# A change to a kernel

A Trainium2 kernel in Tile for eight cores. Each change is traced through the code before it is run; then its result is given, and at the end why.

## The inputs

From the reference program:

~~~python
D_MODEL = 1024
BATCH = 1
SEQ = 256
DEPTH = 2
GRID_W = 64
CTX_LEN = 256
M_HEADS = 4
M_HEAD_DIM = 128
M_WIDTH = M_HEADS * M_HEAD_DIM
M_CHUNK = 128
M_CONV = 5
MLA_HEADS = 8
MLA_Q_RANK = 256
MLA_KV_RANK = 128
MLA_NOPE = 64
MLA_ROPE = 32
MLA_V = 64
MLA_QK = MLA_NOPE + MLA_ROPE
G_HEADS = 8
G_KV_HEADS = 2
G_HEAD_DIM = 64
N_BRANCH = 3
BRANCH_W = 512
D_FF = 2816
Q_BLOCK = 128
ROPE_THETA = 10000.0
EPS = 1e-6
IN_SPLITS = (M_WIDTH, M_WIDTH, M_WIDTH, M_WIDTH, 4 * M_HEADS,
             MLA_Q_RANK, MLA_KV_RANK, MLA_ROPE,
             G_HEADS * G_HEAD_DIM, G_KV_HEADS * G_HEAD_DIM, G_KV_HEADS * G_HEAD_DIM,
             N_BRANCH * D_MODEL)
D_IN = sum(IN_SPLITS)
kernel_name = 'hybrid_mlstm_mla_gqa_prefix_block'
_drawn_inputs = setup_float32
def setup_float32(seed: int = 0) -> dict:
    key = jax.random.key(0)
    ks = jax.random.split(key, 24)
    f32 = jnp.float32
    D = D_MODEL
    def nrm(k, shape, scale):
        return jax.random.normal(k, shape, f32) * scale
    def gain(k, shape):
        return 1.0 + 0.02 * jax.random.normal(k, shape, f32)
    gk = jax.random.split(ks[8], 4)
    b_mgate = jnp.stack([
        nrm(gk[0], (DEPTH, M_HEADS), 0.1),
        jax.random.uniform(gk[1], (DEPTH, M_HEADS), f32, 3.0, 6.0),
        nrm(gk[2], (DEPTH, M_HEADS), 0.1),
        jax.random.uniform(gk[3], (DEPTH, M_HEADS), f32, 3.0, 6.0),
    ], axis=1)
    return {
        'x': nrm(ks[0], (BATCH, SEQ, D), 1.0),
        'c': nrm(ks[1], (BATCH, D), 1.0),
        'ctx': nrm(ks[2], (BATCH, CTX_LEN, D), 1.0),
        'c_ctx': nrm(ks[3], (D,), 1.0),
        'w_mod': nrm(ks[4], (DEPTH, D, 9 * D), 0.5 * D ** -0.5),
        'b_mod': nrm(ks[5], (DEPTH, 9 * D), 0.01),
        'g_norm': gain(ks[6], (DEPTH, 3, D)),
        'w_ffn_in': nrm(ks[7], (DEPTH, 2, D, 2 * D_FF), D ** -0.5),
        'w_ffn_out': nrm(ks[9], (DEPTH, 2, D_FF, D), D_FF ** -0.5),
        'w_in': nrm(ks[10], (DEPTH, D, D_IN), D ** -0.5),
        'b_mgate': b_mgate,
        'w_conv': nrm(ks[11], (DEPTH, M_CONV, 1, 2 * M_WIDTH), M_CONV ** -0.5),
        'g_mhead': gain(ks[12], (DEPTH, M_WIDTH)),
        'g_cq': gain(ks[13], (DEPTH, MLA_Q_RANK)),
        'g_ckv': gain(ks[14], (DEPTH, MLA_KV_RANK)),
        'w_uq': nrm(ks[15], (DEPTH, MLA_Q_RANK, MLA_HEADS * MLA_QK), MLA_Q_RANK ** -0.5),
        'w_ukv': nrm(ks[16], (DEPTH, MLA_KV_RANK, MLA_HEADS * (MLA_NOPE + MLA_V)), MLA_KV_RANK ** -0.5),
        'g_q_mla': gain(ks[17], (DEPTH, MLA_QK)),
        'g_k_mla': gain(ks[18], (DEPTH, MLA_QK)),
        'g_q_gqa': gain(ks[19], (DEPTH, G_HEAD_DIM)),
        'g_k_gqa': gain(ks[20], (DEPTH, G_HEAD_DIM)),
        'w_branch': nrm(ks[21], (DEPTH, N_BRANCH, BRANCH_W, D), BRANCH_W ** -0.5),
        'w_out': nrm(ks[22], (DEPTH, D, D), D ** -0.5),
    }
def setup_float32(seed=0):
    import zlib
    import numpy as np
    out = dict(_drawn_inputs(seed))
    spreads = {}
    factors = {'b_mod': 5.123,
     'g_norm': 8.0,
     'g_mhead': 44.571,
     'g_cq': 8.0,
     'g_ckv': 8.0,
     'g_q_mla': 8.0,
     'g_k_mla': 8.0,
     'g_q_gqa': 8.0,
     'g_k_gqa': 8.0}
    for name, (base, spread) in spreads.items():
        noise = np.random.default_rng([zlib.crc32(name.encode()), seed]).standard_normal(out[name].shape)
        drawn = base * np.exp(spread * noise) if base else spread * noise
        out[name] = __import__('jax').numpy.asarray(drawn.astype(out[name].dtype))
    for name, factor in factors.items():
        out[name] = (out[name] * factor).astype(out[name].dtype)
    return out
def setup_inputs():
    return {k: jnp.asarray(v).astype(jnp.bfloat16) for k, v in setup_float32(0).items()}
~~~

## The kernel

This version passes the check below. Parts that the changes do not touch are left out, as marked.

~~~python
import numpy as np
import concourse.bass as bass
from concourse import mybir
AF = mybir.ActivationFunctionType
ALU = mybir.AluOpType
AX = mybir.AxisListType
BF = mybir.dt.bfloat16
H = mybir.dt.float16
F32 = mybir.dt.float32
I32 = mybir.dt.int32
GRP = [list(range(8))]
EPS = 1e-6
ALL = ("core_a", "core_b", "hbm")
def input_shard_spec():
    return {
        "x": (None, ALL, None),
        "ctx": (None, ALL, None),
        "w_ffn_out": (None, None, ALL, None),
        "w_uq": (None, None, ALL),
        "w_ukv": (None, None, ALL),
        "w_branch": (None, None, None, ALL),
        "w_out": (None, ALL, None),
    }
def _tables():
# ... lines 25 to 29 left out
    def cs(inv):
        ang = np.concatenate([rows * inv, cols * inv], axis=-1)
        c, s = np.cos(ang), np.sin(ang)
        C = np.concatenate([c, c], -1)
        S = np.concatenate([-s, s], -1)
        return [a.reshape(2, 128, -1).transpose(1, 0, 2).reshape(128, -1) for a in (C, S)]
    i = np.arange(128)
    ident = np.eye(128)
    up = (i[:, None] <= i[None, :]).astype(np.float32)
    lo = (i[:, None] >= i[None, :]).astype(np.float32)
    gC, gS = cs(inv_g)
    mC, mS = cs(inv_m)
    const = np.concatenate([ident, up, lo, gC, gS, mC, mS], axis=1).astype(np.float32)
    mask = np.zeros((2, 128, 2, 2, 128), np.float32)
    for p in range(2):
        for j in range(2):
            s = 128 * j + i[:, None]
            q = 128 * p + i[None, :]
            mask[p, :, 0, j, :] = s <= q
            mask[p, :, 1, j, :] = s >= q
    return const, mask.reshape(2, 128, 512)
def kernel(tc, ins, outs):
    nc = tc.nc
    PE, SP = nc.tensor, nc.sync
    clk = dict(PE=25.8, V=25.8, A=25.8, G=25.8, t=25.8, last="PE", start=25.8, table="e")
    SWITCH = {AF.Ln: "l", AF.Exp: "e", AF.Tanh: "e"}
    def spend(e, cost):
        if e == "PE":
            s = max(clk["PE"], clk["start"])
        else:
            s = max(clk[e], clk["t"] + (0.2 if clk["last"] != e else 0.08))
        clk[e] = s + cost
        if e == "G" and 0.7 < cost < 0.75:
            return
        clk["t"] = max(clk["t"], clk[e]) if e == "PE" else clk[e]
        clk["last"] = e
    def size(ap):
        return int(np.prod(ap.shape[1:]))
    def half(*aps):
        return all(mybir.dt.size(x.dtype) == 2 and "PSUM" not in str(type(x.tensor)) for x in aps if hasattr(x, "dtype"))
    class Engine:
        def __init__(self, eng, name):
            self.eng, self.name = eng, name
        def __getattr__(self, op):
# ... lines 74 to 76 left out
            def call(*a, **k):
# ... lines 78 to 86 left out
                elif self.name == "A":
                    c = 0.05 + n * 0.00083
                    if op == "activation":
                        want = SWITCH.get(a[2])
                        if want and want != clk["table"]:
                            clk["table"] = want
                            c += 1.28
                else:
                    c = 0.05 + n * (0.0053 if op == "tensor_scalar" else 0.0021)
                    if len(a) > 3 and a[3] == ALU.pow:
                        c = 0.33 + 0.164 * n
                spend(self.name, c)
                return r
            return call
    V, A, G = Engine(nc.vector, "V"), Engine(nc.scalar, "A"), Engine(nc.gpsimd, "G")
    from contextlib import ExitStack
    es = ExitStack()
    with es:
        cst = es.enter_context(tc.sbuf_pool(name="cst", bufs=1))
        wm = es.enter_context(tc.sbuf_pool(name="wm", bufs=1))
        wf = es.enter_context(tc.sbuf_pool(name="wf", bufs=2))
        wi = es.enter_context(tc.sbuf_pool(name="wi", bufs=1))
        act = es.enter_context(tc.sbuf_pool(name="act", bufs=2))
        act1 = es.enter_context(tc.sbuf_pool(name="act1", bufs=1))
        att = es.enter_context(tc.sbuf_pool(name="att", bufs=4))
        xch = es.enter_context(tc.sbuf_pool(name="xch", bufs=1))
        pools = [
            (96, es.enter_context(tc.sbuf_pool(name="t0", bufs=2)), None),
            (512, es.enter_context(tc.sbuf_pool(name="t512", bufs=8)), "t512"),
            (1024, es.enter_context(tc.sbuf_pool(name="t1k", bufs=6)), "t1k"),
            (2048, es.enter_context(tc.sbuf_pool(name="t2k", bufs=5)), "t2k"),
        ]
        class tmp:
            @staticmethod
            def tile(shape, dt, name):
                n = int(np.prod(shape[1:])) * mybir.dt.size(dt)
                for lim, pool, tag in pools:
                    if n <= lim:
                        return pool.tile(shape, dt, name=name, tag=tag or name)
                raise ValueError(name)
        psA = es.enter_context(tc.psum_pool(name="psA", bufs=6))
        psS = es.enter_context(tc.psum_pool(name="psS", bufs=2))
        def PA(shape, dt=F32):
            return psA.tile(shape, dt, name="pa", tag="pa")
        def PB(shape, dt=F32):
            return psA.tile(shape, dt, name="pa", tag="pa")
        def PS(shape, dt=F32):
            return psS.tile(shape, dt, name="pss", tag="pss")
        last = {}
        def TT(out, a, b, op):
            last["V"] = V.tensor_tensor(out, a, b, op)
        def STT(out, a, s, b, op0, op1):
            last["V"] = V.scalar_tensor_tensor(out, a, s, b, op0, op1)
        def TS(out, a, s1, s2, op0, op1=None):
            if op1 is None:
                V.tensor_scalar(out, a, s1, None, op0)
            else:
                V.tensor_scalar(out, a, s1, s2, op0, op1)
        ev = {}
        def mm(out, l, r, start, stop):
            n = size(r) * 0.00051 * (4 if r.dtype == F32 else 1)
            spend("PE", max(0.027, n))
            PE.matmul(out, l, r, start=start, stop=stop)
        def S(lat=0.0, needs=(), hold=0, want=1, **sets):
            return lat, needs, sets, hold, want
        def tr(out, i, ident_):
            spend("PE", 0.107)
            PE.transpose(out, i, ident_)
        def bcast(dst, src, stream, **kw):
            with tc.collective(replica_groups=GRP, shared_outs=[dst], sems=1, stream=stream) as cc:
                (s,) = cc.sems
                inc = cc.remote_dma_broadcast_einops(dst, src, remote_sem=s, **kw)
                cc.wait_inc(s, inc, acquire=[dst])
        def allgather(dst, src, stream):
            bcast(dst, src, stream, repeat="R p f -> S p R f")
        def gather_tok(dst, src, stream):
            bcast(dst[:].rearrange("p k (r t) -> p k r t", r=8), src[:], stream, repeat="R p k t -> S p k R t")
        def alltoall(dst, src, stream):
            bcast(dst, src, stream, rearrange="R p S f -> S p R f")
        def rsqrt(v, shape, nm):
            y = tmp.tile(shape, F32, name="rq_y" + nm)
            G.tensor_tensor(y[:], v, nhalf[0 : shape[0], 0 : shape[1]], ALU.pow)
            return y[:]
        DC, DR = mybir.DependencyClass, mybir.DependencyReason
        bulk = []
        pace = [900 << 10]
        def load(out, in_, depth=None):
            i = SP.dma_start(out=out, in_=in_)
            n = int(np.prod(out.shape)) * mybir.dt.size(out.dtype)
            depth = pace[0] if depth is None else depth
            if depth:
                fly = 0
                for e, m in reversed(bulk):
                    fly += m
                    if fly > depth:
                        tc.add_manual_dep(i.ins, e, mybir.DependencyInfo(DC.Sync, DR.DATA), reason="paced load")
                        break
            bulk.append((i.ins.name, n))
# ... lines 185 to 193 left out
        NT = tab_np.shape[1]
        pg = G.partition_id()
        p_g = pg % 2
        p_p = PE.partition_id() % 2
        xt = [tmp.tile([32, 1024], BF, name="xt%d" % s) for s in range(2)]
        cv = cst.tile([128, 2, 8], BF, name="cv")
        SP.dma_start(out=cv[:, 0, :], in_=ins["c_ctx"][:].rearrange("(p k) -> p k", k=8))
        A.dma_start(out=cv[:, 1, :], in_=ins["c"][0, :].rearrange("(p k) -> p k", k=8))
        wm01 = wm.tile([128, 8, 256], BF, name="wm01")
# ... lines 203 to 207 left out
        tab = cst.tile([128, NT], F32, name="tab")
# ... lines 209 to 211 left out
        prow = cst.tile([48, 128], BF, name="prow")
        SP.dma_start(out=prow[:], in_=ins["g_norm"][:].rearrange("l n (t c) -> (l n t) c", c=128))
        brow = cst.tile([72, 2, 128], BF, name="brow")
        SP.dma_start(out=brow[:], in_=ins["b_mod"][:].rearrange("l (t c) -> t l c", c=128))
        def load_ffn(l, f, depth=None):
            w1 = wf.tile([128, 8, 2, 352], BF, name="w1")
            w2 = wf.tile([128, 3, 1024], BF, name="w2")
# ... lines 219 to 237 left out
        idb = cst.tile([128, 128], BF, name="idb")
        V.tensor_copy(idb[:], ident)
        idh = cst.tile([128, 128], H, name="idh")
        V.tensor_copy(idh[:], ident)
        onesf = cst.tile([128, 128], F32, name="onesf")
        V.memset(onesf[:], 1.0)
        nhalf = cst.tile([128, 4], F32, name="nhalf")
        V.memset(nhalf[:], -0.5)
        def bconst(val, nm):
            t = cst.tile([128, 128], BF, name=nm)
            V.memset(t[:], val)
            return t
# ... lines 250 to 252 left out
        wm28 = wm.tile([128, 8, 1152], BF, name="wmb", tag="wmb")
# ... lines 254 to 258 left out
        sv = cst.tile([128, 8, 2], H, name="sv")
        thc = cst.tile([128, 2, 8], F32, name="thc")
# ... lines 261 to 263 left out
        for s in range(2):
            ps = PS([128, 8, 32], BF)
            for k in range(8):
                PE.transpose(ps[:, k, :], xt[s][:, 128 * k : 128 * k + 128], idb[0:32, 0:32])
            xs = cst.tile([128, 8, 32], F32, name="x%d" % s)
            V.tensor_copy(xs[:], ps[:])
            x.append(xs)
        def mod_mm(wt, n, nm):
            ps = PS([128, n, 2])
            for i in range(n):
                for k in range(8):
                    mm(ps[:, i, :], wt(k, i), sv[:, k, :], k == 0, k == 7)
            o = cst.tile([128, n * 2], F32, name="mo" + nm)
            TS(o[:], ps[:].rearrange("p i s -> p (i s)"), 0.5, None, ALU.mult)
            d = cst.tile([128, 8, n * 2], F32, name="md" + nm)
            allgather(d[:], o[:], "m")
            return d
        mods = {}
        pt = PS([128, 48], BF)
        PE.transpose(pt[:], prow[:], idb[0:48, 0:48])
        par = cst.tile([128, 48], F32, name="par")
        V.tensor_copy(par[:], pt[:])
        ptb = PS([128, 2, 72], BF)
        for l in range(2):
            PE.transpose(ptb[:, l, :], brow[:, l, :], idb[0:72, 0:72])
        bT = cst.tile([128, 2, 72], F32, name="bT")
        V.tensor_copy(bT[:], ptb[:])
        def finish_mods(l, j0, j1, view):
            n = j1 - j0
            full = cst.tile([128, n, 8, 2], F32, name="mf%d_%d" % (l, j0))
# ... lines 294 to 299 left out
            for j in range(j0, j1):
                v = full[:, j - j0]
                if j % 3 == 1:
                    o = cst.tile([128, 8, 2], F32, name="mA%d_%d" % (l, j))
# ... lines 304 to 306 left out
                elif j % 3 == 2:
                    o = cst.tile([128, 8, 2], F32, name="mG%d_%d" % (l, j))
# ... lines 309 to 314 left out
        def small_params():
            load(tab[:, 128:NT], tab_d[:, 128:NT])
            prow2 = cst.tile([26, 128], BF, name="prow2")
# ... lines 318 to 324 left out
            gm_q = cst.tile([128, 2, 2, 96], BF, name="gmq")
            gg_q = cst.tile([128, 2, 2, 64], BF, name="ggq")
# ... lines 327 to 329 left out
            gmh = cst.tile([128, 2, 128], BF, name="gmh")
            load(gmh[:], ins["g_mhead"][:, bass.ds(h_sp * 128, 128)].unsqueeze(0).to_broadcast([128, 2, 128]))
            bgr = cst.tile([128, 2, 4, 4], BF, name="bgr")
            load(bgr[:], ins["b_mgate"][:].unsqueeze(0).to_broadcast([128, 2, 4, 4]))
            maskf = tmp.tile([128, 512], F32, name="maskf")
            load(maskf[:], mask_d[bass.ds(pid % 2, 1), :, :].rearrange("o p f -> p (o f)"))
            return prow2, gm_q, gg_q, gmh, bgr, maskf
        def small_compute(prow2, bgr, maskf):
            bg = cst.tile([128, 2, 4], F32, name="bg")
            V.tensor_copy(bg[:].rearrange("p l (g o) -> p (l g) o", o=1), bgr[:].rearrange("p l g h -> p (l g) h")[:, :, bass.ds(h_v, 1)])
            maskb = cst.tile([128, 2, 2, 128], H, name="maskb")
            V.tensor_copy(maskb[:].rearrange("p a b c -> p (a b c)"), maskf[:])
            pt2 = PS([128, 26], BF)
            PE.transpose(pt2[:], prow2[:], idb[0:26, 0:26])
            par2 = cst.tile([128, 26], F32, name="par2")
            V.tensor_copy(par2[:], pt2[:])
            return bg, maskb, par2
        def load_mixer(l):
            W = {}
            wqk = wi.tile([128, 8, 2, 128], BF, name="wqk")
            wt = wi.tile([128, 8, 324], BF, name="wt")
            wg16 = wi.tile([128, 8, 16], BF, name="wg16")
            wo = wi.tile([128, 8, 128], BF, name="wo")
            wgt = wi.tile([128, 8, 3, 128], BF, name="wgt")
            wl = wi.tile([128, 8, 416], BF, name="wl")
            wbm = wi.tile([128, 4, 128], BF, name="wbm")
            wbag = wi.tile([128, 8, 128], BF, name="wbag")
            wout = wi.tile([128, 1024], BF, name="wout")
            wuq = wi.tile([128, 2, 96], BF, name="wuq")
            wukv = wi.tile([128, 128], BF, name="wukv")
            def col(out, off, n):
                load(out, ins["w_in"][l, :, bass.ds(off, n)].rearrange("(k p) c -> p k c", p=128))
# ... lines 362 to 379 left out
            dg = wi.tile([128, 2, 5, 128], BF, name="dg")
            W.update(wqk=wqk, wt=wt, wo=wo, wgt=wgt, wl=wl, wbm=wbm, wbag=wbag, wout=wout, wuq=wuq, wukv=wukv, dg=dg, wg16=wg16)
            return W
        def prep_mixer(l, W):
            V.tensor_copy(
                W["wt"][:, :, 192:196].unsqueeze(3),
                W["wg16"][:].rearrange("p k (g h) -> p k g h", g=4)[:, :, :, bass.ds(h_v, 1)],
            )
            for qk in range(2):
                for j in range(5):
                    c = 6 + 10 * qk + 5 * l + j
                    TS(W["dg"][:, qk, j, :], idb[:], SC[2][:, c : c + 1], None, ALU.mult)
        SN = ("c", "l")
        SC = []
        def tok_rsqrt(ps, n, nm):
            v = tmp.tile([32, n], F32, name="nv" + nm)
            TS(v[:], ps, EPS, None, ALU.add)
            r = rsqrt(v[:], [32, n], nm)
            return r
        def tok_bcast(r, n):
            pb = PS([128, n, 32])
            for i in range(n):
                mm(pb[:, i, :], r[:, i : i + 1].to_broadcast([32, 128]), ident[0:32, 0:32], True, True)
            return pb
        def norm_gen(s, Aj, Bj, out, key):
            xs = x[s]
            sq = tmp.tile([128, 8, 32], BF, name="sq")
            A.activation(sq[:], xs[:], AF.Square, scale=1.0 / 32)
            xa = tmp.tile([128, 8, 32], F32, name="xa")
# ... lines 409 to 416 left out
            t = tmp.tile([128, 8, 32], F32, name="nt")
            TT(t[:], xa[:], pb[:].to_broadcast([128, 8, 32]), ALU.mult)
            h = act.tile([128, 8, 32], H, name="h" + SN[s])
            TT(h[:], t[:], Bj[:, :, s : s + 1].to_broadcast([128, 8, 32]), ALU.add)
            hall = xch.tile([128, 8, 256], H, name="hall" + SN[s])
# ... lines 422 to 424 left out
        def trans_gen(s, src, gate, nxt, out, key):
            dst = xch.tile([128, 8, 256], H, name="rs" + SN[s], tag="yag" + SN[s])
            alltoall(dst[:], src[s][:], SN[s])
            yield S(2.9, needs=["mods%d" % gate[0]] + (["mods%d" % nxt[0]] if nxt else []))
            ps = PS([128, 8, 32])
            for r in range(8):
                mm(ps[:].rearrange("p k t -> p (k t)"), idh[:], dst[:, r, :], r == 0, r == 7)
            t = tmp.tile([128, 8, 32], F32, name="ru")
            TT(t[:], ps[:], mods[gate][:, :, s : s + 1].to_broadcast([128, 8, 32]), ALU.mult)
            TT(x[s][:], x[s][:], t[:], ALU.add)
            if nxt:
                yield from norm_gen(s, mods[nxt[0], nxt[1] + 1], mods[nxt[0], nxt[1]], out, key)
        def out_proj(s, lhs, n_k, rhs, out, key, act_evac):
            src = act.tile([128, 8, 8, 32], H, name="osrc")
            for d2 in range(4):
                ps = PA([128, 2, 256])
                for e in range(2):
                    for k in range(n_k):
                        mm(ps[:, e, :], lhs(k, 2 * d2 + e), rhs(k), k == 0, k == n_k - 1)
                o = src[:, :, 2 * d2 : 2 * d2 + 2, :].rearrange("p r e t -> p e r t")
                i = ps[:].rearrange("p e (r t) -> p e r t", r=8)
                if d2 in act_evac:
                    A.copy(o, i)
                else:
                    V.tensor_copy(o, i)
                if d2 < 3:
                    yield S()
            out[s] = src[:].rearrange("p r k t -> p r (k t)")
            yield S(**{"src" + key: 0.0})
        def silu_gen(m, key):
            M, ps, u = UP[key, m]
            th = tmp.tile([128, 256], F32, name="fth")
            A.activation(th[0:M], ps[0:M, 0, :], AF.Tanh, scale=0.5)
            yield S(0.1, hold=1, want=0)
            t1 = tmp.tile([128, 256], F32, name="ft1")
            STT(t1[0:M], th[0:M], 1.0, ps[0:M, 0, :], ALU.add, ALU.mult)
            STT(u[0:M, m, :], t1[0:M], 1.0 / 32, ps[0:M, 1, :], ALU.mult, ALU.mult)
            yield S(**{"fu%s%d" % (key, m): 0.0})
        UP = {}
        def ffn_gen(s, h, w, out, key):
            hall = h[s][1]
            w1, w2 = w1w2[w]
            u = act.tile([128, 3, 256], H, name="u")
            for m in range(3):
                M = 128 if m < 2 else 96
                ps = PA([128, 2, 256])
                for ab in range(2):
# ... lines 472 to 479 left out
                    if ab == 0:
                        yield S(hold=1, want=0)
                UP[key, m] = (M, ps, u)
                yield S(needs=["fu%s%d" % (key, i) for i in range(3)] if m == 2 else [], **{"fb%s%d" % (key, m): 0.0})
            def lhs(k, d):
                M = 128 if k < 2 else 96
                return w2[0:M, k, 128 * d : 128 * d + 128]
            yield from out_proj(s, lhs, 3, lambda k: u[0 : (128 if k < 2 else 96), k, :], out, key, (0, 1, 3))
        def latents_gen(l, s, hs, W, lat):
            h = hs[s][0]
            ps = PS([128, 4, 32])
            for m in range(4):
                M = 128 if m < 3 else 32
                for k in range(8):
                    mm(ps[0:M, m, :], W["wl"][:, k, 128 * m : 128 * m + M], h[:, k, :], k == 0, k == 7)
            sq = tmp.tile([128, 3, 32], BF, name="lsq")
            A.activation(sq[:, 0:2], ps[:, 0:2, :], AF.Square, scale=1.0 / 16)
            A.activation(sq[:, 2], ps[:, 2, :], AF.Square, scale=128 ** -0.5)
            lr = tmp.tile([128, 3, 32], F32, name="lr")
            A.copy(lr[:], ps[:, 0:3, :])
            lt = act1.tile([128, 4, 32], H, name="lt" + SN[s])
# ... lines 501 to 503 left out
            p2 = PS([32, 2])
            mm(p2[:, 0:1], sq[:, 0, :], onb[:, 0:1], True, False)
            mm(p2[:, 0:1], sq[:, 1, :], onb[:, 0:1], False, True)
            mm(p2[:, 1:2], sq[:, 2, :], onb[:, 0:1], True, True)
            rt = tok_rsqrt(p2[:], 2, "l")
            yield S(0.1)
# ... lines 510 to 513 left out
            lall = xch.tile([128, 4, 256], H, name="lall" + SN[s])
            gather_tok(lall, lt, SN[s])
            lat[s] = lall
            yield S(**{"lall%d%d" % (l, s): 2.3})
        CQ = 0.25 * 128 ** -0.5
        def qk_gen(l, s, hs, W, queries, R):
            zp = act.tile([128, 2, 260], H, name="zp")
# ... lines 521 to 534 left out
            th = tmp.tile([128, 2, 256], F32, name="cth")
            A.activation(th[:, lo:2, :], pc[:, lo:2, :], AF.Tanh, scale=0.5)
            yield S(0.1, hold=1, want=0)
            kT = act1.tile([128, 256], H, name="kT" + SN[s])
            STT(kT[:], th[:, 1, :], 1.0, pc[:, 1, :], ALU.add, ALU.mult)
            R[s]["kT"] = kT
            if queries:
                qT = act1.tile([128, 128], H, name="qT" + SN[s])
# ... lines 543 to 545 left out
            yield S(**{"Q%d%d" % (l, s): 0.0})
        def tm_gen(l, s, hs, W, queries, R):
            v1 = act1.tile([128, 2, 129], H, name="v1" + SN[s])
            gv = act1.tile([128, 2, 64], H, name="gv" + SN[s])
            gt = act1.tile([128, 2, 4], F32, name="gt" + SN[s])
            V.memset(v1[:, :, 128:129], CQ)
            xn = act.tile([128, 2, 2, 64], F32, name="gxn")
            sq = tmp.tile([128, 2, 2, 64], F32, name="gsq")
            pts = []
            R[s].update(v1=v1, gv=gv, gt=gt)
            for t in range(2):
                pt_ = PA([128, 324])
                for k in range(8):
                    mm(pt_[:], hs[s][1][:, k, 128 * t : 128 * t + 128], W["wt"][:, k, :], k == 0, k == 7)
                A.activation(sq[:, t], pt_[:, 196:324].rearrange("p (a d) -> p a d", a=2), AF.Square, scale=0.125)
                TT(gt[:, t, :], pt_[:, 192:196], SC[0][:, l, :], ALU.add)
                A.activation(v1[:, t, 0:128], pt_[:, 0:128], AF.Copy, scale=CQ)
                V.tensor_copy(gv[:, t, :], pt_[:, 128:192])
                pts.append(pt_[:, 196:324])
                yield S(hold=1) if t == 0 else S(hold=2, want=0, **{"gt%d%d" % (l, s): 0.0})
            xb = yield from qk_norm(s, pts, sq, xn, gg_q[:, l], 64, 0, gC, gS, "g")
            yield S(0.1)
            R[s]["gq"], R[s]["gk"] = qk_T(s, xb, 64, "g", queries)
            yield S(**{"g%d%d" % (l, s): 0.0})
        def qk_norm(s, pts, sq, xn, gain, d, o, Ct, St, nm):
            vs = tmp.tile([128, 4], F32, name="gvs" + nm)
            V.tensor_reduce(vs[:], sq[:].rearrange("p t a d -> p (t a) d"), AX.X, ALU.add)
            v = tmp.tile([128, 4], F32, name="gvv" + nm)
            TS(v[:], vs[:], EPS, None, ALU.add)
            r = rsqrt(v[:], [128, 4], nm)
            yield S(0.1, hold=2, want=0)
            xb = act.tile([128, 2, 2, d], H, name=nm + "xb")
            dst = xb if s == 0 else xn
            for t in range(2):
                for a in range(2):
                    STT(dst[:, t, a, :], pts[t][:, d * a : d * a + d], r[:, 2 * t + a : 2 * t + a + 1], gain[:, a, :], ALU.mult, ALU.mult)
            n = d - o
            if s == 1:
                hf = n // 2
                t1 = tmp.tile([128, 2, 2, n], F32, name=nm + "r1")
                t2 = tmp.tile([128, 2, 2, n], F32, name=nm + "r2")
                for t in range(2):
                    Cb = Ct[:, t, :].unsqueeze(1).to_broadcast([128, 2, n])
                    TT(t1[:, t], xn[:, t, :, o:d], Cb, ALU.mult)
                    TT(t2[:, t, :, 0:hf], xn[:, t, :, o + hf : d], St[:, t, 0:hf].unsqueeze(1).to_broadcast([128, 2, hf]), ALU.mult)
                    TT(t2[:, t, :, hf:n], xn[:, t, :, o : o + hf], St[:, t, hf:n].unsqueeze(1).to_broadcast([128, 2, hf]), ALU.mult)
                TT(xb[:, :, :, o:d], t1[:], t2[:], ALU.add)
                if o:
                    A.copy(xb[:, :, :, 0:o], xn[:, :, :, 0:o])
            return xb
        def qk_T(s, xb, d, nm, queries):
            ps = PB([128, 2, 256], H)
            lo = 0 if queries else 1
            for a in range(lo, 2):
                for t in range(2):
                    tr(ps[0:d, a, 128 * t : 128 * t + 128], xb[:, t, a, :], idh[:])
            qkT = act1.tile([128, 2, 256], H, name=nm + "qkT" + SN[s])
            A.copy(qkT[0:d, lo:2], ps[0:d, lo:2])
            return qkT[0:d, 0, :], qkT[0:d, 1, :]
        def mla_gen(l, s, lat, W, queries, R):
            lall = lat[s]
            xn = act.tile([128, 2, 2, 96], F32, name="mxn")
            sq = tmp.tile([128, 2, 2, 96], F32, name="msq")
            mv = act1.tile([128, 2, 64], H, name="mv" + SN[s])
            pts = []
            for t in range(2):
                ps = PB([128, 256])
                def L(c, n=128):
                    return lall[0:n, c, 128 * t : 128 * t + 128]
                mm(ps[:, 0:96], L(0), W["wuq"][:, 0, :], True, False)
                mm(ps[:, 0:96], L(1), W["wuq"][:, 1, :], False, True)
                mm(ps[:, 96:160], L(2), W["wukv"][:, 0:64], True, True)
                mm(ps[:, 160:192], L(3, 32), idh[0:32, 0:32], True, True)
                mm(ps[:, 192:256], L(2), W["wukv"][:, 64:128], True, True)
                A.activation(sq[:, t], ps[:, 0:192].rearrange("p (a d) -> p a d", a=2), AF.Square, scale=96 ** -0.5)
                A.copy(mv[:, t, :], ps[:, 192:256])
# ... lines 622 to 627 left out
        def att_gen(l, s, hd, t, R, pTs):
# ... lines 629 to 634 left out
            for i, ks in enumerate(st):
                mm(ps[:, 256 * i : 256 * i + 256], q[:, 128 * t : 128 * t + 128], R[ks][hd + "k"], True, True)
            mx = tmp.tile([128, 1], F32, name="amx")
            V.reduce_max(mx[:], ps[:, 0:nk], AX.X)
            nm = tmp.tile([128, 1], F32, name="anm")
            TS(nm[:], mx[:], -scale, None, ALU.mult)
            pe = att.tile([128, 512], H, name="ape")
            sm = tmp.tile([128, 1], F32, name="asm")
            A.activation(pe[:, 0:nk], ps[:, 0:nk], AF.Exp, bias=nm[:], scale=scale, accum_out=sm[:])
            yield S(0.1, want=0)
            rc = tmp.tile([128, 1], F32, name="arc")
            V.reciprocal(rc[:], sm[:])
            di = att.tile([128, 128], H, name="adi")
# ... lines 648 to 650 left out
            for j in range(nj):
                mm(pp[:, j, :], pe[:, 128 * j : 128 * j + 128], di[:], True, True)
            if (l, s, hd) not in pTs:
                pTs[l, s, hd] = act.tile([128, 4, 256], H, name="pT")
            A.copy(pTs[l, s, hd][:, 0:nj, 128 * t : 128 * t + 128], pp[:, 0:nj, :])
            yield S(**{"a%s%d%d%d" % (hd, t, l, s): 0.0})
        def av_gen(l, s, hd, R, ys, pTs):
            st = [0] if s == 0 else [0, 1]
            nj = 2 * len(st)
            pT = pTs[l, s, hd]
            lo = 64 if hd == "g" else 0
            po = PS([128, 256])
            for j in range(nj):
                mm(po[lo : lo + 64, :], R[st[j // 2]][hd + "v"][:, j % 2, :], pT[:, j, :], j == 0, j == nj - 1)
            yo, yag = ys[s][0][lo : lo + 64, 128:384], ys[s][2][lo : lo + 64]
            A.copy(yo, po[lo : lo + 64, :])
            allgather(yag, yo, SN[s])
            yield S(**{"y%s%d%d" % (hd, l, s): 2.3, "d%s%d%d" % (hd, l, s): 0.0})
        def mg_gen(l, s, R, gs):
            gt = R[s]["gt"]
            f = tmp.tile([128, 2, 2], F32, name="mg_f")
            fv = gt[:].rearrange("p t (d g) -> p g d t", g=2)
            ab = tmp.tile([128, 2, 2], F32, name="mg_ab")
            A.activation(ab[:], fv[:, 1], AF.Abs)
            ex = tmp.tile([128, 2, 2], F32, name="mg_ex")
            A.activation(ex[:], ab[:], AF.Exp, scale=-1.0)
            ln = tmp.tile([128, 2, 2], F32, name="mg_ln")
            A.activation(ln[:], ex[:], AF.Ln, bias=onesf[:, 0:1])
            yield S(0.1, needs=["ft%d0" % l] if s else [])
            prev = gs.get(s - 1)
            STT(f[:], fv[:, 1], 0.0, ln[:], ALU.min, ALU.subtract)
            pre = tmp.tile([128, 2, 2], F32, name="mg_pre")
# ... lines 683 to 688 left out
            ftot = act1.tile([128, 2], F32, name="ftot" + SN[s])
# ... lines 690 to 693 left out
            for d in range(2):
                mm(pb[:, d, :], upT if d == 0 else loT, f[:, d, :], True, False)
                mm(pb[:, d, :], onesf[:], pre[:, d, :], False, True)
            bb = act1.tile([128, 2, 2], F32, name="bb" + SN[s])
            V.tensor_copy(bb[:], pb[:])
            cc = act1.tile([128, 2, 2], F32, name="cc" + SN[s])
# ... lines 700 to 702 left out
            for d in range(2):
                for t in range(2):
                    mm(pr[:, d, 128 * t : 128 * t + 128], cc[:, d, t : t + 1].to_broadcast([128, 128]), ident, True, True)
            cr = tmp.tile([128, 2, 256], F32, name="mg_cr")
            A.copy(cr[:], pr[:])
            yield S(0.1, needs=["K%d0" % l] if s else [])
            M = xch.tile([128, 2, 256], F32, name="mM" + SN[s])
            i0 = 0.0 if prev is None else prev["M"][:, 0, 255:256]
# ... lines 711 to 716 left out
        def og_gen(l, s, hs, W, R):
# ... lines 718 to 720 left out
            to = tmp.tile([128, 128], F32, name="ml_to")
            A.activation(to[:], po[:], AF.Tanh, scale=0.5)
            yield S(0.1)
            sg = tmp.tile([128, 128], F32, name="ml_sg")
            TS(sg[:], to[:], 0.5, 0.5, ALU.mult, ALU.add)
            gg = act.tile([128, 128], F32, name="ml_gg")
# ... lines 727 to 729 left out
        def ml_gen(l, s, R, gs, hs, W, ys):
# ... lines 731 to 735 left out
            mo = tmp.tile([1, 2, 128], F32, name="ml_mo")
# ... lines 737 to 739 left out
            for d in range(2):
                mm(pm[:, d : d + 1], mo[:, d, :], onesf[0:1, 0:1], True, True)
            mc = tmp.tile([128, 2], F32, name="ml_mc")
            TT(mc[:].unsqueeze(2), pm[:].unsqueeze(2), g["b"][:, :, bass.ds(p_v, 1)], ALU.add)
            mn = tmp.tile([128, 2], F32, name="ml_mn")
            TS(mn[:], mc[:], -1.0, 80.0, ALU.mult, ALU.min)
            em = tmp.tile([128, 2], F32, name="ml_em")
            A.activation(em[:], mn[:], AF.Exp)
            pS = PB([128, 4, 128])
            for i, ks in enumerate(st):
                for t in range(2):
                    mm(pS[:, 2 * i + t, :], R[ks]["kT"][:, 128 * t : 128 * t + 128], qT[:], True, True)
            ATs, Es = [], []
            for d in range(2):
                D = tmp.tile([128, 4, 128], F32, name="ml_D")
# ... lines 755 to 760 left out
                E = tmp.tile([128, 4, 128], H, name="ml_E")
                A.activation(E[:, 0:nk], D[:, 0:nk], AF.Exp, scale=-1.0)
                Es.append(E)
            yield S(0.1, hold=1, want=0)
            for d in range(2):
                E = Es[d]
                TT(E[:, nk - 2 : nk], E[:, nk - 2 : nk], SC[1][:, d], ALU.mult)
                AT = att.tile([128, 4, 128], BF, name="ml_A")
# ... lines 769 to 773 left out
            for d in range(2):
                AT = ATs[d]
# ... lines 776 to 778 left out
                dn = tmp.tile([128, 1], F32, name="ml_dn")
                TS(dn[:], pn[:, 128:129], -1.0, em[:, d : d + 1], ALU.mult, ALU.max)
                TT(dn[:], dn[:], pn[:, 128:129], ALU.max)
                rc = tmp.tile([128, 1], F32, name="ml_rc")
                V.reciprocal(rc[:], dn[:])
                hh = tmp.tile([128, 128], F32, name="ml_h%d" % d)
# ... lines 785 to 791 left out
            sq = tmp.tile([128, 128], F32, name="ml_sq")
            vs = tmp.tile([128, 1], F32, name="ml_vs")
            A.activation(sq[:], hh[:], AF.Square, scale=128 ** -0.5, accum_out=vs[:])
            yield S(0.1)
            v = tmp.tile([128, 1], F32, name="ml_v")
            TS(v[:], vs[:], EPS, None, ALU.add)
            r = rsqrt(v[:], [128, 1], "h")
            yield S(0.1)
            y = tmp.tile([128, 128], H, name="ml_y")
            STT(y[:], hh[:], r, gg[:], ALU.mult, ALU.mult)
            yield S(0.1)
            pt_ = PS([128, 128], H)
            tr(pt_[:], y[:], idh[:])
            V.tensor_copy(ys[s][0][:, 0:128], pt_[:])
            allgather(ys[s][1][:], ys[s][0][:, 0:128], SN[s])
            yield S(**{"yM%d%d" % (l, s): 2.3})
        def gate_gen(l, s, hs, W, gth):
            for n in range(3):
                pg_ = PA([128, 256])
                for k in range(8):
                    mm(pg_[:], W["wgt"][:, k, n, :], hs[s][1][:, k, :], k == 0, k == 7)
                th = xch.tile([128, 256], F32, name="gth%d" % n + SN[s])
                A.activation(th[:], pg_[:], AF.Tanh, scale=0.5)
                gth[s, n] = th
                yield S(**({"G%d%d" % (l, s): 0.0} if n == 2 else {}))
        def merge_gen(l, s, W, ys, gth, src, key):
            acc = None
            for n in (2, 1, 0):
                pp = PA([128, 256])
                if n == 0:
                    for hh in range(4):
                        mm(pp[:].rearrange("p (r t) -> p r t", r=2), W["wbm"][:, hh, :], ys[s][1][:, 2 * hh : 2 * hh + 2, :], hh == 0, hh == 3)
                else:
                    lo = 0 if n == 1 else 64
                    for r in range(8):
                        mm(pp[:], W["wbag"][lo : lo + 64, r, :], ys[s][2][lo : lo + 64, r, :], r == 0, r == 7)
                pr = tmp.tile([128, 256], F32, name="mpr%d" % n)
                STT(pr[:], gth[s, n][:], 1.0, pp[:], ALU.add, ALU.mult)
                if acc is None:
                    acc = pr
                else:
                    nx = act.tile([128, 256], H, name="mT") if n == 0 else tmp.tile([128, 256], F32, name="mt01")
                    TT(nx[:], acc[:], pr[:], ALU.add)
                    acc = nx
                yield S(needs={2: ["ym%d%d" % (l, s)], 1: ["yM%d%d" % (l, s)], 0: []}[n])
            mT = acc
            yield from out_proj(s, lambda k, d: W["wout"][:, 128 * d : 128 * d + 128], 1, lambda k: mT[:], src, key, (0, 2))
        def run(g):
            for _ in g:
                pass
        active = []
        def add(prio, g, needs=(), at=0.0, high=False, after=False, want=1):
            active.append(dict(prio=prio, f=g, g=None, needs=list(needs), ready=at, hold=0, want=want))
        def step(a):
            from contextlib import nullcontext
            start = max(clk["PE"], when(a))
            clk["start"] = clk["t"] = when(a)
            clk["last"] = "PE"
            if a["g"] is None:
                a["g"] = a["f"]()
                if a["prio"] == 20:
                    a["prio"] = 19
            try:
                lat, needs, sets, a["hold"], a["want"] = next(a["g"])
            except StopIteration:
                active.remove(a)
                return
            end = clk["t"]
            a["ready"], a["needs"] = end + lat, list(needs)
            for k, d in sets.items():
                ev[k] = end + d
                if k.startswith("fb"):
                    for b in active:
                        if k in b["needs"]:
                            b["hold"] = 1
        def when(a):
            if a["want"] and a["want"] > 6 - sum(b["hold"] for b in active):
                return None
            if any(n not in ev for n in a["needs"]):
                return None
            return max([a["ready"]] + [ev[n] for n in a["needs"]])
        def pick(c):
            return (max(when(c), clk["PE"]), c["prio"])
        def drive():
            while active:
                c = [pick(a) + (i,) for i, a in enumerate(active) if when(a) is not None]
                assert c, [(a["needs"], a["prio"]) for a in active]
                step(active[min(c)[2]])
        def until(k):
            while not all(n in ev for n in k):
                c = [pick(a) + (i,) for i, a in enumerate(active) if when(a) is not None]
                assert c, [(a["needs"], a["prio"]) for a in active]
                step(active[min(c)[2]])
        def mod_gen(wt, n, nm, l, j0, j1):
            d = mod_mm(wt, n, nm)
            yield S(2.5)
            finish_mods(l, j0, j1, d[:].rearrange("p r (i s) -> p (r i) s", s=2))
            yield S(**{"mods%d" % l: 0.0})
        def load_gen(f):
            f()
            yield S()
        HS = [{} for _ in range(6)]
        SRC = [{} for _ in range(6)]
        R = [{0: {}, 1: {}} for _ in range(2)]
        LAT, GS, GTH, YS = ([{}, {}] for _ in range(4))
        W, PT = {}, {}
        def add_mixer(l, st):
            E = lambda *k: ["%s%d%d" % (n, l, s) for n, s in k]
            for s in range(2):
# ... lines 901 to 905 left out
                add(6 + pq, lambda s=s, q=q: qk_gen(l, s, HS[st], W[l], q, R[l]), h)
                add(1 + pq, lambda s=s: mg_gen(l, s, R[l], GS[l]), E(("gt", s)), high=True)
                add(2 + pq, lambda s=s, q=q: mla_gen(l, s, LAT[l], W[l], q, R[l]), ["lall%d%d" % (l, s)], want=2)
                if q:
                    src_ = act1.tile([128, 384], H, name="ys" + SN[s])
                    ym = xch.tile([128, 8, 128], H, name="ym" + SN[s])
                    yag = xch.tile([128, 8, 256], H, name="yag" + SN[s])
                    YS[l][s] = (src_, ym, yag)
                    ss = range(s + 1)
                    add(30 + pr, lambda s=s: gate_gen(l, s, HS[st], W[l], GTH[l]), h)
                    add(8 + pr, lambda s=s: ml_gen(l, s, R[l], GS[l], HS[st], W[l], YS[l]), E(*[(n, i) for i in ss for n in ("K", "Q", "gt")]) + E(("og", s)), high=True)
                    add(12 + pr, lambda s=s: og_gen(l, s, HS[st], W[l], R[l]), h)
                    for hd in "gm":
                        for t in range(2):
# ... lines 920 to 923 left out
                            )
                        add(9 + pr, lambda s=s, hd=hd: av_gen(l, s, hd, R[l], YS[l], PT), E(("a%s0" % hd, s), ("a%s1" % hd, s)), want=0)
                    add(1 + pr, lambda s=s: merge_gen(l, s, W[l], YS[l], GTH[l], SRC[st], "%d%d" % (st, s)), E(("G", s), ("yg", s)))
        def add_ffn(st, w, s, more=()):
            key = "%d%d" % (st, s)
            add(20, lambda: ffn_gen(s, HS[st], w, SRC[st], key), ["hall" + key] + list(more))
            for m in range(3):
                add(17, lambda m=m: silu_gen(m, key), ["fb%s%d" % (key, m)], want=0)
        def add_trans(st, s, gate, nxt):
            k = "%d%d" % (st, s)
            add(0, lambda: trans_gen(s, SRC[st], gate, nxt, HS[st + 1] if nxt else None, "%d%d" % (st + 1, s)), ["src" + k], high=True)
        PEO = tc.manual_schedule(engines={mybir.EngineType.PE, mybir.EngineType.DVE, mybir.EngineType.Activation})
        with PEO:
# ... lines 937 to 947 left out
            def prep0():
                SC.extend(small_compute(prow2, bgr, maskf))
                yield S()
                prep_mixer(0, W[0])
                yield S(prep0=0.0)
            def prep1():
                prep_mixer(1, W[1])
                yield S(prep1=0.0)
            add(18, prep0, ["src01"])
            add_mixer(0, 1)
            wm1 = wm.tile([128, 8, 1152], BF, name="wmb2", tag="wmb")
            def load_wm1():
                for kh in range(8):
                    load(
                        wm1[:, kh : kh + 1, :],
                        ins["w_mod"][1, :, bass.ds(pid * 1152, 1152)].rearrange("(p k) c -> p k c", k=8)[:, kh : kh + 1, :],
                    )
            def load_w10():
                w1w2[1, 0] = load_ffn(1, 0)
            load_w10()
            add(35, lambda: load_gen(load_wm1), ["G00"], want=0)
            add(19, lambda: mod_gen(lambda k, i: wm1[:, k, 128 * i : 128 * i + 128], 9, "c", 1, 0, 9), ["src11"], want=0)
            for s in range(2):
                add_trans(1, s, (0, 5), (0, 6))
                add_ffn(2, (0, 1), s)
                add_trans(2, s, (0, 8), (1, 0))
                add_ffn(3, (1, 0), s)
                add_trans(3, s, (1, 2), (1, 3))
            def loads1():
                W[1] = load_mixer(1)
                yield S(W1=20.0)
            def loads2():
                w1w2[1, 1] = load_ffn(1, 1)
                yield S(W11=8.0)
            add(0, loads1, ["src10", "src11"], want=0)
            add(2, prep1, ["src30", "hall31", "W1"], want=0)
            add_mixer(1, 4)
            add(0, loads2, ["src31"], want=0)
            add_trans(4, 1, (1, 5), (1, 6))
            add_ffn(5, (1, 1), 1, ["W11"])
            add_trans(5, 1, (1, 8), None)
            drive()
        xo = tmp.tile([128, 8, 32], BF, name="xo")
        V.tensor_copy(xo[:], x[1][:])
        pso = PS([32, 8, 128], BF)
        for k in range(8):
            PE.transpose(pso[:, k, :], xo[:, k, :], idb[:])
        ot = tmp.tile([32, 1024], BF, name="ot")
        V.tensor_copy(ot[:], pso[:].rearrange("p k c -> p (k c)"))
        fin = wm.tile([32, 8, 1024], BF, name="fin", tag="wmb")
        allgather(fin[:], ot[:], "l")
        SP.dma_start(out=outs[0][0].rearrange("(r i) d -> i r d", i=32), in_=fin[:])
~~~

## The check

Each version is built for the chip and then run in the instruction-level simulator with its race detector on. The run must end, and the outputs must be finite and agree with the reference within bounds. A version can fail by a data race, a semaphore race, a deadlock, NaN or inf, wrong values, a read of memory that it has not written, or a refusal by the build. The simulator fills memory that was never written with NaN and refuses most reads of bytes that still belong to an earlier tile. Tile gives a tile its slot at its first write; tiles of one tag take their slots in the order in which the code first writes them, while other ready work may be reordered; a deadlock over slots is found when the kernel is built.

## Change 1, to the kernel above

~~~diff
--- before.py
+++ after.py
@@ -48,6 +48,21 @@
             mask[p, :, 0, j, :] = s <= q
             mask[p, :, 1, j, :] = s >= q
     return const, mask.reshape(2, 128, 512)
+ORDER = [
+    1, 1, 6, 2, 1, 2, 1, 6, 3, 6, 6, 6, 3, 7, 7, 8, 1, 8, 1, 4, 4, 0, 1, 1, 6, 9, 1, 1, 9, 6, 6, 6, 5, 6, 0, 10,
+    5, 11, 10, 5, 11, 10, 5, 10, 12, 27, 12, 13, 27, 13, 12, 27, 15, 28, 28, 16, 13, 28, 16, 31, 13, 19, 17, 17,
+    30, 17, 29, 28, 13, 16, 29, 15, 30, 15, 28, 20, 30, 15, 19, 30, 20, 20, 29, 15, 35, 36, 21, 32, 32, 36, 30,
+    34, 36, 34, 14, 31, 14, 21, 21, 35, 35, 31, 14, 18, 37, 18, 38, 39, 22, 32, 33, 33, 24, 23, 41, 23, 33, 26,
+    23, 33, 38, 24, 38, 39, 39, 42, 18, 24, 18, 33, 25, 18, 40, 33, 18, 33, 33, 18, 18, 26, 41, 26, 41, 26, 26,
+    41, 41, 26, 26, 44, 41, 41, 55, 43, 44, 55, 44, 66, 55, 55, 44, 56, 43, 56, 57, 57, 56, 56, 56, 56, 59, 59,
+    58, 58, 45, 45, 46, 46, 45, 45, 47, 45, 45, 47, 48, 48, 45, 45, 45, 45, 49, 56, 56, 56, 56, 49, 60, 49, 60,
+    49, 60, 60, 50, 50, 50, 61, 51, 51, 50, 52, 52, 50, 50, 53, 53, 61, 61, 61, 63, 63, 61, 61, 62, 62, 64, 50,
+    64, 50, 61, 50, 50, 54, 67, 61, 61, 61, 65, 54, 65, 54, 65, 54, 65, 68, 73, 88, 68, 69, 69, 73, 80, 74, 74,
+    73, 68, 76, 78, 75, 74, 70, 69, 74, 77, 72, 69, 75, 70, 70, 74, 71, 78, 69, 71, 78, 76, 71, 76, 71, 77, 71,
+    76, 82, 81, 77, 76, 81, 81, 72, 72, 82, 82, 75, 83, 80, 79, 79, 84, 85, 84, 84, 85, 85, 86, 79, 79, 79, 79,
+    87, 79, 79, 87, 87, 87, 87, 87, 87, 89, 89, 89, 89, 90, 90, 90, 90, 90, 90, 91, 91, 92, 92, 93, 93, 90, 90,
+    90, 90, 94, 94,
+]
 def kernel(tc, ins, outs):
     nc = tc.nc
     PE, SP = nc.tensor, nc.sync
@@ -147,8 +162,8 @@
             n = size(r) * 0.00051 * (4 if r.dtype == F32 else 1)
             spend("PE", max(0.027, n))
             PE.matmul(out, l, r, start=start, stop=stop)
-        def S(lat=0.0, needs=(), hold=0, want=1, **sets):
-            return lat, needs, sets, hold, want
+        def S(lat=0.0, needs=(), hold=0, want=1, pe=False, **sets):
+            return lat, needs, sets, hold, want, pe
         def tr(out, i, ident_):
             spend("PE", 0.107)
             PE.transpose(out, i, ident_)
@@ -448,7 +463,7 @@
                 else:
                     V.tensor_copy(o, i)
                 if d2 < 3:
-                    yield S()
+                    yield S(pe=True)
             out[s] = src[:].rearrange("p r k t -> p r (k t)")
             yield S(**{"src" + key: 0.0})
         def silu_gen(m, key):
@@ -562,7 +577,7 @@
                 A.activation(v1[:, t, 0:128], pt_[:, 0:128], AF.Copy, scale=CQ)
                 V.tensor_copy(gv[:, t, :], pt_[:, 128:192])
                 pts.append(pt_[:, 196:324])
-                yield S(hold=1) if t == 0 else S(hold=2, want=0, **{"gt%d%d" % (l, s): 0.0})
+                yield S(hold=1, pe=True) if t == 0 else S(hold=2, want=0, **{"gt%d%d" % (l, s): 0.0})
             xb = yield from qk_norm(s, pts, sq, xn, gg_q[:, l], 64, 0, gC, gS, "g")
             yield S(0.1)
             R[s]["gq"], R[s]["gk"] = qk_T(s, xb, 64, "g", queries)
@@ -813,7 +828,7 @@
                 th = xch.tile([128, 256], F32, name="gth%d" % n + SN[s])
                 A.activation(th[:], pg_[:], AF.Tanh, scale=0.5)
                 gth[s, n] = th
-                yield S(**({"G%d%d" % (l, s): 0.0} if n == 2 else {}))
+                yield S(pe=True, **({"G%d%d" % (l, s): 0.0} if n == 2 else {}))
         def merge_gen(l, s, W, ys, gth, src, key):
             acc = None
             for n in (2, 1, 0):
@@ -852,12 +867,12 @@
                 if a["prio"] == 20:
                     a["prio"] = 19
             try:
-                lat, needs, sets, a["hold"], a["want"] = next(a["g"])
+                lat, needs, sets, a["hold"], a["want"], pe = next(a["g"])
             except StopIteration:
                 active.remove(a)
                 return
             end = clk["t"]
-            a["ready"], a["needs"] = end + lat, list(needs)
+            a["ready"], a["needs"] = (clk["PE"] if pe else end) + lat, list(needs)
             for k, d in sets.items():
                 ev[k] = end + d
                 if k.startswith("fb"):
@@ -872,6 +887,12 @@
             return max([a["ready"]] + [ev[n] for n in a["needs"]])
         def pick(c):
             return (max(when(c), clk["PE"]), c["prio"])
+        def replay(order):
+            gens = {}
+            for i in order:
+                if i not in gens:
+                    gens[i] = active[i]["f"]()
+                next(gens[i], None)
         def drive():
             while active:
                 c = [pick(a) + (i,) for i, a in enumerate(active) if when(a) is not None]
@@ -986,7 +1007,7 @@
             add_trans(4, 1, (1, 5), (1, 6))
             add_ffn(5, (1, 1), 1, ["W11"])
             add_trans(5, 1, (1, 8), None)
-            drive()
+            replay(ORDER)
         xo = tmp.tile([128, 8, 32], BF, name="xo")
         V.tensor_copy(xo[:], x[1][:])
         pso = PS([32, 8, 128], BF)
~~~

### Trace

1. The hunks in diff order.
 - `ORDER` is a literal list of indices 0 to 94. It touches no memory itself.
 - `S` gains `pe=False` and returns six values.
 - `out_proj`, the first `tm_gen` yield and `gate_gen` yield with `pe=True`.
 - `step` unpacks six values and may take `clk["PE"]` as the ready time.
 - `replay` indexes `active`, keeps a generator per index and calls `next(gens[i], None)`. It does not look at `needs`, `hold` or `want`.
 - `drive()` becomes `replay(ORDER)`. This alters the issue order on PE, DVE and ACT, and so the demand on the tags `pa`, `pss`, `t512`, `t1k`, `t2k` and the `t0` names.

2. Six values from `S`: does any consumer still take five? Generators pass the tuple up by `yield` or `yield from`. `step` takes six, and `replay` discards the result. The clock changes are dead weight under `replay`, unless an `until` in the left-out lines before it runs. This closes.

3. Do the indices match `active`? `replay` never removes an entry, so indices are stable. Counting back from 94: `add_trans(5, 1, ...)` is 94, `ffn_gen` is 90 with silus 91 to 93, `add_trans(4, 1)` is 89, and `loads2` is 88. `add_mixer(1, 4)` has 5 adds for s=0 and 15 for s=1, so it is 68 to 87. `prep1` is 67 and `loads1` is 66. The two loops of 11 adds are 44 to 65, `mod_gen` is 43 and `load_wm1` is 42. `add_mixer(0, 1)` has 30, so it is 12 to 41, and `prep0` is 11. Some adds sit in left-out lines of `add_mixer`; the counts fit, since 12 occurs three times and 13 five times, as `latents_gen` and `tm_gen` need. An earlier removal would shift everything, but 94 as the last entry fits.

4. Are generators run far enough? 90 occurs 6+4=10 times, which equals 2·3 yields plus 4 in `out_proj`. 87 occurs 7 times, equal to 3+4. 94 occurs twice: the second `next` runs the final residual and stops, which the `None` default absorbs. 13 occurs 5 times: t0, t1, `qk_norm`, `S(0.1)`, the end. This closes.

5. Does any read precede its producer in code order? First trips: `1, 1, 6, 2`; silu 2 reads `UP[key, 0]`, set in the second step of 1. Out projection of 1 (steps 7 and later) follows 2, 3 and 4 twice each. Trans 5 takes its second step after the second 0, when `mods` exists. Middle: 18 (`ml_gen`) starts after the third 14, fifth 15 and second 19. Merge 41 starts after 37 and the third 32; its second step follows 40, and its third follows the eighth 33. Merge 26 likewise follows 22, then 25, then the eighth 18. Last: 94 follows the tenth 90. Event order holds.

6. `pa` has six banks, and `replay` no longer enforces `want`. Around `28, 28, 16`: 13 holds two, 28 holds two and 16 takes two, six in all. The second 16 releases two before 31 takes two. The fourth 13 releases two before 19 and 17. Six is not exceeded on the printed holds; `mla_gen`'s yields are partly left out.

7. `t1k` has six slots. `ml_E` is 4·128·2 = 1024 bytes, two per `ml_gen` call, held over a yield. With 18 and 33 both there, four are live, and 41's `mpr2` makes five. The third 33 frees two before 26 takes one. No overflow shows.

8. The `t0` pool has `bufs=2`, and its tag is the tile name. In `att_gen`, `sm = tmp.tile([128, 1], F32, name="asm")` is 4 bytes, so it goes there: two slots for `asm` in all. It is first written by the ACT `Exp` through `accum_out=sm[:]`. Then comes `yield S(0.1, want=0)`, and only the following step reads it in `V.reciprocal(rc[:], sm[:])`. So each attention generator holds one `asm` slot from its Exp step until its reciprocal step. How many overlap?

9. Which step is which? Each attention index occurs three times; two yields are printed, so one lies in lines left out. Lines 629 to 634 must supply `st`, `nk`, `nj`, `scale`, `q` and `ps`. Lines 648 to 650 must write `di` and make `pp`. The printed `want=0` announces a step that needs no `pa` bank, which fits a further yield between `di` and `pp`. On that reading step 1 ends after the Exp and step 2 contains the reciprocal. The position itself is unseen; this is an inference.

10. First crowding: `35, 36, 21, 32, 32, 36`. The Exp of 21 is the third `asm`. DVE next runs the reciprocal of 36, which needs only the Exp of 36, earlier on ACT. That frees a slot, and 21 proceeds. No cycle if slots come from a free pool.

11. Second crowding, in order: `38, 39, 22, 32, 33, 33, 24, 23, 41, 23, 33, 26, 23, 33, 38, 24, 38, 39, 39`. Before it 20, 21, 35 and 36 have all had their three steps, so their slots are free. The Exps of 38 and 39 take both slots. The Exp of 24 is third and waits for a reciprocal of 38 or 39. The Exp of 23 is behind it on ACT, and also behind it in the tag's first-write order. On DVE the next attention step is the second 23, whose reciprocal needs the Exp of 23. The second 38, with the reciprocal that would free a slot, is four entries after 23's third.

12. The cycle: Exp of 24 waits for the reciprocal of 38; that waits in DVE order for the reciprocal of 23; that waits for the Exp of 23; that waits behind the Exp of 24. Could DVE run 38's reciprocal early? The block is under `tc.manual_schedule(engines={PE, DVE, Activation})`, which names both engines concerned, and the Trainium skill's PSUM page calls the Scalar and Vector queues strict FIFO. Program order on these two engines closes the ring, unless that call leaves them free to reorder. A free pool does not help, since neither slot is freed before the ring.

13. The remaining part: layer 1 has `82, 81, 77, 76, 81, 81` and `84, 85, 84, 84, 85, 85`, never more than two `asm` live. `ape` and `adi` have four slots and at most four users. `rq_yg` has two users for two slots. `wm1` is loaded at 42 before 43 uses it.

14. Weighing: indices, event order and PSUM counts fit. The fault met first is the two-slot `asm` tag, asked for by four attention steps in an order where the third and fourth come before either holder's reader. The forecast is a slot deadlock that the build finds. The doubt is the unseen yield in `att_gen` and how strictly the manual schedule fixes DVE order.

Verdict before the run: it deadlocks (chance of passing: 27 in 100).

### Result

The version deadlocked.

~~~text
concourse.bass_interp.DeadlockException: Deadlock detected!
Tile asm_1493 (needed by I-1494, InstActivation from kernel.py::93) is waiting for a slot of tag 'asm' (without tag= or offset=, a tile's tag is its name) of pool 't0' (bufs=2); all of that tag's slots are held by asm_1425, asm_1435.
Tile wbm_1897 (needed by I-1917, InstDMACopy from kernel.py::189) is waiting for a slot of tag 'wbm' (without tag= or offset=, a tile's tag is its name) of pool 'wi' (bufs=1); all of that tag's slots are held by wbm_331.
If the tiles on a line above must be live at the same time, raise bufs= for their tag or give some of them another tag.
Core 0, ins I-1503, InstActivation from kernel.py::93 deadlocked waiting for instruction I-1494, InstActivation from kernel.py::93 to start in instruction I-1503
Core 0, ins I-1516, InstReciprocal from kernel.py::93 deadlocked waiting for instruction I-1503, InstActivation from kernel.py::93 to complete in instruction I-1516
Core 0, ins I-1537, InstMatmult from kernels/kernel.p
~~~

## Trying a fix

Steps 11 and 12 found it: asm_1425 and asm_1435 belong to 38 and 39, asm_1493 and I-1494 to 24, I-1503 and I-1516 to 23. Four sums need slots; `att` has four. The `wbm` line is downstream. The last line is cut.

~~~diff
--- before.py
+++ after.py
@@ -655,5 +655,5 @@
             TS(nm[:], mx[:], -scale, None, ALU.mult)
             pe = att.tile([128, 512], H, name="ape")
-            sm = tmp.tile([128, 1], F32, name="asm")
+            sm = att.tile([128, 1], F32, name="asm")
             A.activation(pe[:, 0:nk], ps[:, 0:nk], AF.Exp, bias=nm[:], scale=scale, accum_out=sm[:])
             yield S(0.1, want=0)
~~~

The four Exps of 38, 39, 24 and 23 each get a slot in pool `att`, so the reciprocal of 23 can run and 38's follows. The tag has two more slots than before, each for a 4-byte row, so space should hold. `amx` and `anm` end within their step, and `ape` already has four slots. The risk is a later crowding of `pa`, `t1k` or `t2k` in layer 1 that this stall hid. Chance of passing: 77 in 100.

The patched version passed the check.

The run confirms that the slots of `asm` were the fault and that the `wbm` line needed no cure of its own. It does not test layer 1's crowding one tag at a time, and the patched version was not run on a chip. The patch cures the fault: `ORDER` and every other changed line stay, no order is added, and two more small slots are the price. Another place to mend is `ORDER`: the second steps of both 38 and 39, which hold their reciprocals, could come before the first 24. Moving only one of them is not enough, because the `Exp` of 24 would take the freed slot and the `Exp` of 23 would then wait in the same kind of ring. That reordering was not run.

## Why change 1 failed

Two rules on slots decide, together with the engine order of step 12. By the check's text a tile takes its slot at its first write; the message shows both slots of `asm` held, and by the printed code each tile is in use until its reciprocal has read it. Before the change `drive()` chose the next step by its modelled clock, and the order it produced passed. Nothing in it counts `asm` slots, so that order, which is not printed, was the protection.

On a chip. The build stops while the instructions are being ordered, so no program exists and nothing reaches a chip.

The trace in hindsight. The forecast was right. Steps 8, 11 and 12 decided it.

Step 11 is false where it says the second 38 "is four entries after 23's third": the sequence reads `23, 33, 38`, so it is two entries after. The cycle is unaffected.

Step 9 inferred the position of a left-out yield. The message shows a reciprocal waiting for an `Exp`, which fits that reading but does not show where the yield stands. The order on the Vector engine, which step 12 left open, is not in the printed part of the message; the deadlock itself agrees with it, since an early reciprocal of 38 or 39 would have freed a slot. Step 5 took entries 0 to 6 from left-out adds, step 6 rested on left-out `mla_gen` lines, and step 7 on left-out `ml_gen` lines for which step of 33 frees the `ml_E` tiles. In the patched version only the pool of `sm` differs and the same `ORDER` passes, so nothing that steps 3 to 7 counted raises a second failure.

To carry over. When a dynamic issue order is replaced by a fixed list, count for each tag how many tiles sit between first write and last read at once. Compare that with the `bufs` of the pool, including tiny tiles that get a tag of their own by name. A higher count alone is not a deadlock: in step 10 three generators ask for two slots, and a holder's reader can still run. It is a deadlock when the waiting first write holds back, directly or through an engine's order, the last reader of every tile that holds a slot.
